# A change to a kernel

A Trainium2 kernel in Tile. Each change is traced through the code before it is run; then its result is given, and at the end why.

## The inputs

From the reference program:

~~~python
D_MODEL = 1024
BATCH = 1
SEQ = 256
DEPTH = 1
HEAD_DIM = 64
MEM_LEN = 256
NORM_EPS = 1e-6
NEG = -1e30
SCALE = HEAD_DIM ** -0.5
A_HEADS = 4
A_CONFIGS = ((128, 1), (512, 4), (2048, 16))
B_HEADS = 4
SB_BLOCK = 128
C_HEADS = 4
C_KV_HEADS = 2
C_WINDOW = 128
D_HEADS = 4
MOBA_BLOCK = 256
MOBA_TOPK = 3
MOBA_QCHUNK = 16
BAND_BLOCK = 128
REL_BUCKETS = 32
REL_MAX_DIST = 2048
A_BIAS_LO = 0
C_BIAS_LO = A_HEADS
D_BIAS_LO = A_HEADS + C_HEADS
REL_HEADS = A_HEADS + C_HEADS + D_HEADS
X_HEADS = 4
X_HEAD_DIM = 64
X_W = X_HEADS * X_HEAD_DIM
X_SCALE = X_HEAD_DIM ** -0.5
D_FF = 4 * D_MODEL
A_W = A_HEADS * HEAD_DIM
B_W = B_HEADS * HEAD_DIM
C_QW = C_HEADS * HEAD_DIM
C_KVW = C_KV_HEADS * HEAD_DIM
D_W = D_HEADS * HEAD_DIM
IN_WIDTH = 3 * A_W + 3 * B_W + C_QW + 2 * C_KVW + 3 * D_W
MIX_WIDTH = A_W + B_W + C_QW + D_W
kernel_name = "hybrid_dilated_stickbreak_swa_moba_block"
_drawn_inputs = setup_inputs
def setup_inputs(seed: int = 0) -> dict:
    key = jax.random.key(seed)
    ks = jax.random.split(key, 17)
    f32 = jnp.float32
    def nrm(k, shape, scale):
        return jax.random.normal(k, shape, f32) * scale
    def gain(k, shape):
        return 1.0 + 0.02 * jax.random.normal(k, shape, f32)
    return {
        "x": nrm(ks[0], (BATCH, SEQ, D_MODEL), 1.0),
        "mem": nrm(ks[1], (BATCH, MEM_LEN, D_MODEL), 1.0),
        "rel_table": nrm(ks[2], (REL_BUCKETS, REL_HEADS), 0.5),
        "g_mix": gain(ks[3], (DEPTH, D_MODEL)),
        "w_in": nrm(ks[4], (DEPTH, D_MODEL, IN_WIDTH), D_MODEL ** -0.5),
        "g_group": gain(ks[5], (DEPTH, MIX_WIDTH)),
        "sinks": nrm(ks[6], (DEPTH, C_HEADS), 0.5),
        "w_out": nrm(ks[7], (DEPTH, MIX_WIDTH, D_MODEL), MIX_WIDTH ** -0.5),
        "g_cross": gain(ks[8], (DEPTH, D_MODEL)),
        "g_mem": gain(ks[9], (DEPTH, D_MODEL)),
        "w_xq": nrm(ks[10], (DEPTH, D_MODEL, X_W), D_MODEL ** -0.5),
        "w_xkv": nrm(ks[11], (DEPTH, D_MODEL, 2 * X_W), D_MODEL ** -0.5),
        "w_xo": nrm(ks[12], (DEPTH, X_W, D_MODEL), X_W ** -0.5),
        "g_mlp": gain(ks[13], (DEPTH, D_MODEL)),
        "w_up": nrm(ks[14], (DEPTH, D_MODEL, D_FF), D_MODEL ** -0.5),
        "w_down": nrm(ks[15], (DEPTH, D_FF, D_MODEL), D_FF ** -0.5),
        "g_final": gain(ks[16], (D_MODEL,)),
    }
def setup_inputs(seed=0):
    import zlib
    import numpy as np
    out = dict(_drawn_inputs(seed))
    spreads = {}
    factors = {'g_group': 3.573,
     'sinks': 8.0,
     'g_cross': 8.0,
     'g_mem': 8.0,
     'g_mlp': 9.764,
     'g_final': 8.136}
    for name, (base, spread) in spreads.items():
        noise = np.random.default_rng([zlib.crc32(name.encode()), seed]).standard_normal(out[name].shape)
        drawn = base * np.exp(spread * noise) if base else spread * noise
        out[name] = __import__('jax').numpy.asarray(drawn.astype(out[name].dtype))
    for name, factor in factors.items():
        out[name] = (out[name] * factor).astype(out[name].dtype)
    return out
~~~

## The kernel

This version passes the check below.

~~~python
import math
from contextlib import ExitStack
import numpy as np
import concourse.bass as bass
import concourse.tile as tile
from concourse import mybir
from concourse.masks import make_identity
from concourse._compat import with_exitstack
F32 = mybir.dt.float32
F32R = mybir.dt.float32r
BF16 = mybir.dt.bfloat16
AF = mybir.ActivationFunctionType
ALU = mybir.AluOpType
PSUM = bass.MemoryType.PSUM
P = 128
S = 256
D = 1024
KB = D // P
FF = 4096
E = 64
EPS = 1e-6
RAW = 5
SPL = 5
SPL2 = 3
NPRE = 2
WARM = 8
LAST = 2
BIG = 1e30
STRIP = 384
NROW = 13
def _constants():
    d = np.arange(STRIP) - 127
    n = np.maximum(d, 0)
    nf = np.maximum(n, 1).astype(np.float32)
    large = 16 + (np.log(nf / np.float32(16)) / np.float32(math.log(2048 / 16)) * np.float32(16)).astype(np.int32)
    bucket = np.where(n < 16, n, np.minimum(large, 31))
    onehot = np.zeros((32, STRIP), np.float32)
    cols = np.arange(STRIP)[d >= 0]
    onehot[bucket[cols], cols] = -1.0
    cnt = ((d >= 0) & (d <= 128)).astype(np.int64) + ((d >= 0) & (d % 4 == 0)) + ((d >= 0) & (d % 16 == 0))
    mask = np.zeros((NROW, STRIP), np.float32)
    mask[0:4] = np.where(cnt > 0, -np.log(np.maximum(cnt, 1)), BIG)
    mask[4:8] = np.where((d >= 0) & (d < 128), 0.0, BIG)
    mask[8:12] = np.where(d >= 0, 0.0, BIG)
    mask[12] = np.where(d > 0, 0.0, BIG)
    return onehot, mask
class Order:
    def __init__(self):
        self.now = 0.0
        self.ready = {}
    def signal(self, key, latency):
        self.ready[key] = self.now + latency
    def run(self, streams, until=None):
        while True:
            live = [s for s in streams if not s["done"]]
            if not live or (until is not None and all(k in self.ready for k in until)):
                return
            for s in live:
                key = s["key"]
                s["at"] = max(s["time"], self.ready.get(key, math.inf)) if key is not None else s["time"]
            s = next((s for s in live if s["at"] <= self.now), None)
            if s is None:
                s = min(live, key=lambda s: s["at"])
                assert s["at"] < math.inf, [(s["name"], s["key"]) for s in live]
                self.now = s["at"]
            s["key"] = None
            try:
                got = next(s["gen"])
            except StopIteration:
                s["done"] = True
                continue
            if isinstance(got, tuple) and not isinstance(got[0], str):
                self.now += got[0]
                s["time"] = self.now + got[1]
            else:
                s["key"] = got
def stream(name, gen):
    return {"name": name, "gen": gen, "time": 0.0, "key": None, "done": False}
@with_exitstack
def trunk(ctx: ExitStack, tc: tile.TileContext, a: dict, out: bass.AP):
    nc = tc.nc
    ctx.enter_context(tc.manual_schedule(engines={mybir.EngineType.PE}))
    const = ctx.enter_context(tc.tile_pool(name="const", bufs=1))
    wp = ctx.enter_context(tc.tile_pool(name="wp", bufs=SPL))
    big = ctx.enter_context(tc.tile_pool(name="big", bufs=2))
    work = ctx.enter_context(tc.tile_pool(name="work", bufs=2))
    small = ctx.enter_context(tc.tile_pool(name="small", bufs=4))
    dram = ctx.enter_context(tc.tile_pool(name="dram", bufs=1, space=bass.MemoryType.DRAM))
    ps = ctx.enter_context(tc.tile_pool(name="ps", bufs=4, space=PSUM))
    nc.scalar.preload_act_table_set("natural_log_exp_and_others")
    def row(ap, p=P):
        return bass.AP(tensor=ap.tensor, offset=ap.offset, ap=[[0, p], [1, ap.shape[-1]]])
    w_in, w_out = a["w_in"][0], a["w_out"][0]
    w_xq, w_xkv, w_xo = a["w_xq"][0], a["w_xkv"][0], a["w_xo"][0]
    w_up, w_down = a["w_up"][0], a["w_down"][0]
    def cols(w, c0, n=256):
        return w.rearrange("(kb p) c -> p kb c", p=P)[:, :, c0:c0 + n]
    def rows(w, r0, n=256):
        return w[r0:r0 + n, :].rearrange("(rb p) c -> p rb c", p=P)
    units = {}
    for i, n in enumerate(("aq", "ak", "av", "bq", "bk", "bv", "cq", "ckv", "dq", "dk", "dv")):
        units[n] = cols(w_in, 256 * i)
    for i in range(4):
        units["out", i] = rows(w_out, 256 * i)
    units["xk"], units["xv"], units["xq"], units["xo"] = cols(w_xkv, 0), cols(w_xkv, 256), cols(w_xq, 0), rows(w_xo, 0)
    for i in range(16):
        units["up", i], units["down", i] = cols(w_up, 256 * i), rows(w_down, 256 * i)
    first = ["av", "aq", "ak", "bq", "bk", "bv", "cq", "ckv", "dq", "dk", "dv",
             ("out", 0), ("out", 1), ("out", 2), ("out", 3), "xk", "xq", "xv", "xo"]
    mlp = [("up", i) for i in range(NPRE + 1)]
    for i in range(16):
        mlp += [("down", i)] + ([("up", i + NPRE + 1)] if i + NPRE + 1 < 16 else [])
    order = first + mlp
    assert sorted(map(str, order)) == sorted(map(str, units))
    pos = {u: i for i, u in enumerate(order)}
    halves = [(u, i) for u in order for i in range(2)]
    raw, split = {}, {}
    pools = {"split": wp, "limit": 2 * len(first), "ahead": SPL - 2}
    def fetch(i):
        for j in range(len(raw), min(i + 1, len(halves))):
            u, part = halves[j]
            n, c = units[u].shape[1] // 2, units[u].shape[2]
            raw[j] = wp.tile([P, n, c], F32, tag="raw", name="raw", bufs=RAW)
            nc.sync.dma_start(raw[j], units[u][:, part * n:(part + 1) * n])
    def do_split(i):
        for j in range(len(split), min(i + 1, len(halves), pools["limit"])):
            fetch(j + RAW - 1)
            pool = wp if j < 2 * len(first) or j % (SPL + SPL2) < SPL else pools["split"]
            shp = list(raw[j].shape)
            hi = pool.tile(shp, F32R, tag="whi", name="whi")
            lo = pool.tile(shp, F32R, tag="wlo", name="wlo")
            if halves[j][0] == "cq":
                for r in range(2):
                    src = raw[j].rearrange("p k (g r e) -> p k r g e", g=2, r=2)[:, :, r]
                    hv, lv = (z[:, :, r * P:(r + 1) * P].rearrange("p k (g e) -> p k g e", g=2) for z in (hi, lo))
                    nc.scalar.activation(hv, src, AF.Copy)
                    nc.vector.tensor_sub(lv, src, hv.bitcast(F32))
            else:
                nc.scalar.activation(hi, raw[j], AF.Copy)
                nc.vector.tensor_sub(lo, raw[j], hi.bitcast(F32))
            split[j] = (hi, lo)
    class Unit:
        def __init__(self, u):
            self.i, self.n = 2 * pos[u], units[u].shape[1] // 2
        def __call__(self, k, sl=slice(None)):
            j = self.i + k // self.n
            do_split(j + pools["ahead"])
            return tuple(z[:, k % self.n, sl] for z in split[j])
    g_mix = const.tile([KB, P], F32, name="g_mix")
    nc.scalar.dma_start(g_mix, a["g_mix"][0].rearrange("(k p) -> k p", p=P))
    xt = [big.tile([P, D], F32, tag="x", name="x") for _ in range(2)]
    nc.sync.dma_start(xt[0], a["x"][0, 0:P, :])
    fetch(1)
    nc.sync.dma_start(xt[1], a["x"][0, P:S, :])
    ident = const.tile([P, P], F32, name="ident")
    make_identity(nc, ident)
    mhalf = const.tile([P, 1], F32, name="mhalf")
    nc.gpsimd.memset(mhalf, -0.5)
    warm = const.tile([P, 512], BF16, name="warm")
    nc.vector.memset(warm, 0.0)
    gain = {}
    def load_gain(name):
        gain[name] = big.tile([P, D], F32, tag="gain", name=name, bufs=3)
        nc.sync.dma_start(gain[name], row(a[name]))
    attn_ctx = ExitStack()
    attn = attn_ctx.enter_context(tc.tile_pool(name="attn", bufs=2))
    scratch = attn.tile([P, 4, S], F32, tag="w1", name="scratch", bufs=1).rearrange("p h s -> p (h s)")
    onehot, smask = scratch[0:32, 0:STRIP], scratch[0:NROW, STRIP:2 * STRIP]
    nc.gpsimd.dma_start(onehot, a["onehot"])
    rel = const.tile([32, NROW], F32, name="rel")
    nc.gpsimd.memset(rel, 0.0)
    nc.gpsimd.dma_start(rel[:, 0:12], a["rel_table"])
    nc.gpsimd.dma_start(smask, a["smask"])
    sink = const.tile([P, 4], F32, name="sink")
    nc.gpsimd.dma_start(sink, row(a["sinks"]))
    nsink = const.tile([P, 4], F32, name="nsink")
    def pst(shape, name):
        return ps.tile(shape, F32, tag="ps", name=name)
    def acct(shape, name):
        return ps.tile(shape, F32, tag="acc", name=name)
    def rstd_of(ssq, n):
        v = small.tile([P, 1], F32, tag="var", name="var")
        nc.vector.tensor_scalar(v, ssq, 1.0 / n, EPS, op0=ALU.mult, op1=ALU.add)
        r = small.tile([P, 1], F32, tag="rstd", name="rstd", bufs=8)
        nc.gpsimd.tensor_tensor(r, v, mhalf, op=ALU.pow)
        return r
    def rstd_row(src):
        n = src.shape[1]
        sq = work.tile([P, D], BF16, tag="sq", name="sq", bufs=1)
        ssq = small.tile([P, 1], F32, tag="ssq", name="ssq")
        nc.scalar.activation(sq[:, 0:n], src, AF.Square, accum_out=ssq)
        return rstd_of(ssq, n)
    def split_to(hi, lo, src):
        nc.scalar.activation(hi, src, AF.Copy)
        nc.vector.tensor_sub(lo, src, hi.bitcast(F32))
    def transpose4(h, hi, lo, t, k0, n):
        pt = pst([P, 4, P], "pt")
        for k in range(n):
            nc.tensor.transpose(pt[:, k, :], h[:, k * P:(k + 1) * P], ident)
        sl = (slice(None), slice(k0, k0 + n), slice(t * P, (t + 1) * P))
        split_to(hi[sl], lo[sl], pt[:, :n, :])
    def pair(tag, name, n=KB, bufs=None):
        return tuple(big.tile([P, n, S], F32R, tag=tag + x, name=name + x, bufs=bufs) for x in ("hi", "lo"))
    def mm3(dst, l, r, start, stop):
        (lh, ll), (rh, rl) = l, r
        nc.tensor.matmul(dst, lh, rh, start=start, stop=False)
        nc.tensor.matmul(dst, lh, rl, start=False, stop=False)
        nc.tensor.matmul(dst, ll, rh, start=False, stop=stop)
    def blk(hT, k, sl=slice(None)):
        return hT[0][:, k, sl], hT[1][:, k, sl]
    def tsl(t):
        return slice(t * P, (t + 1) * P)
    def proj_T(dst, w, i, hT):
        for k in range(KB):
            mm3(dst, w(k, tsl(i)), blk(hT, k), k == 0, k == KB - 1)
            yield 0.33, 0
    def proj(dst, w, hT, t):
        for k in range(KB):
            mm3(dst, blk(hT, k, tsl(t)), w(k), k == 0, k == KB - 1)
            yield 0.33, 0
    order_ = Order()
    signal = order_.signal
    h1 = pair("hT", "h1")
    gT = const.tile([P, KB], F32, name="gT")
    pw = pst([P, 512], "warm")
    for _ in range(WARM):
        nc.tensor.matmul(pw, warm[:, 0:P], warm, start=True, stop=True)
    pg = pst([P, KB], "pg")
    nc.tensor.transpose(pg, g_mix, ident[0:KB, 0:KB])
    nc.vector.tensor_copy(gT, pg)
    r1 = []
    xT = []
    for t in range(2):
        xT.append(work.tile([P, KB, P], F32, tag="h", name="xT"))
        for n in range(2):
            ks = slice(4 * n, 4 * n + 4)
            pt = pst([P, 4, P], "pt")
            for k in range(4):
                nc.tensor.transpose(pt[:, k, :], xt[t][:, tsl(4 * n + k)], ident)
            nc.vector.tensor_tensor(xT[t][:, ks, :], pt, gT[:, ks, None].to_broadcast([P, 4, P]), op=ALU.mult)
            split_to(h1[0][:, ks, tsl(t)], h1[1][:, ks, tsl(t)], xT[t][:, ks, :])
        if t == 0:
            do_split(1)
        r1.append(rstd_row(xt[t]))
    rq = const.tile([P, S], F32, name="rq")
    rk = const.tile([P, S], F32, name="rk")
    def spread_rstd():
        pr = pst([P, 2, P], "pr")
        for t in range(2):
            nc.tensor.transpose(pr[:, t, :], r1[t].to_broadcast([P, P]), ident)
        nc.scalar.activation(rk, pr.rearrange("p a b -> p (a b)"), AF.Copy)
        nc.scalar.activation(rq, pr.rearrange("p a b -> p (a b)"), AF.Copy, scale=-0.125)
    bias = attn.tile([P, NROW, S], F32, tag="bias", name="bias", bufs=1)
    def make_bias():
        nc.vector.tensor_scalar(nsink, sink, -1.0, None, op0=ALU.mult)
        pstrip = pst([P, 512], "pstrip")
        nc.tensor.matmul(pstrip[:NROW, :STRIP], rel, onehot, start=True, stop=True)
        nc.vector.tensor_add(smask, pstrip[:NROW, :STRIP], smask)
        dstrip = dram.tile([NROW, STRIP], F32, name="dstrip")
        nc.gpsimd.dma_start(dstrip, smask)
        toe = bass.AP(tensor=dstrip.tensor, offset=dstrip.offset, ap=[[1, P], [STRIP, NROW], [1, S]])
        nc.gpsimd.dma_start(bias, toe)
    qkv = {}
    yT = [pair("yT", "yT", 2, bufs=5) for _ in range(4)]
    def proj_q(u):
        w = Unit(u)
        pq = acct([P, 2, S], "pq")
        for i in range(2):
            yield from proj_T(pq[:, i, :], w, i, h1)
        q = work.tile([P, 2, S], F32, tag="q", name="q")
        nc.vector.tensor_tensor(q, pq, rq[:, None, :].to_broadcast([P, 2, S]), op=ALU.mult)
        return q
    def proj_k(u):
        w = Unit(u)
        pk = acct([P, 2, S], "pk")
        for i in range(2):
            yield from proj_T(pk[:, i, :], w, i, h1)
        k = attn.tile([P, 2, S], F32, tag="k", name="k")
        nc.vector.tensor_tensor(k, pk, rk[:, None, :].to_broadcast([P, 2, S]), op=ALU.mult)
        return k
    def new_v(n):
        v = attn.tile([P, 2, n, E + 1], F32, tag=f"v{n}", name="v", bufs=2 if n == 4 else 1)
        nc.gpsimd.memset(v[:, :, :, E:E + 1], 1.0)
        return v
    def proj_v(u):
        w = Unit(u)
        v = new_v(4)
        for t in range(2):
            pv = acct([P, 4, E], "pv")
            if u == "av":
                for n in range(2):
                    for p in ((0, 0), (1, 0), (0, 1)):
                        for k in range(4 * n, 4 * n + 4):
                            nc.tensor.matmul(pv, h1[p[0]][:, k, tsl(t)], w(k)[p[1]],
                                             start=k == 0 and p == (0, 0), stop=k == KB - 1 and p == (0, 1))
                yield 2.6, 0
            else:
                yield from proj(pv, w, h1, t)
            nc.scalar.activation(v[:, t, :, 0:E], pv, AF.Copy, scale=r1[t])
        return v
    def projections():
        for gi, n in enumerate("abcd"):
            if gi == 0:
                v = yield from proj_v("av")
                spread_rstd()
                make_bias()
                yield 0.8, 0
                load_gain("g_group")
            q = yield from proj_q(n + "q")
            if gi == 2:
                k = yield from proj_k("ckv")
                v = new_v(2)
                yield 0, 1.0
                pt = pst([P, 4, P], "pt")
                for t in range(2):
                    nc.tensor.transpose(pt[:, t, :], k[:, 1, tsl(t)], ident)
                for t in range(2):
                    nc.scalar.activation(v[:, t, :, 0:E], pt[:, t, :].rearrange("p (g e) -> p g e", g=2), AF.Copy)
                yield 0.22, 0
            else:
                k = yield from proj_k(n + "k")
                if gi:
                    v = yield from proj_v(n + "v")
            qkv[gi] = (q, k, v)
            signal(("qkv", gi), 1.0)
            if gi == 1:
                load_mem()
            if gi == 2:
                mem_norm()
        yield from mem_T()
    def own(h):
        return h // 2, h // 2, h % 2
    def grouped(h):
        return h % 2, 0, h // 2
    def transpose_probs(w, t, pool):
        res = []
        if t == 0:
            pt = pst([P, 4, P], "pt")
            for h in range(4):
                nc.tensor.transpose(pt[:, h, :], w[:, h, :], ident)
            s0 = pool.tile([P, 4, P], F32, tag="pT0", name="pT0")
            nc.vector.tensor_copy(s0, pt)
            return [[s0[:, h, :]] for h in range(4)]
        for g in range(2):
            pt = pst([P, 2, 2, P], "pt")
            for h in range(2):
                for j in range(2):
                    nc.tensor.transpose(pt[:, h, j, :], w[:, 2 * g + h, tsl(j)], ident)
            s1 = pool.tile([P, 2, 2, P], F32, tag="pT1", name="pT1", bufs=3)
            nc.vector.tensor_copy(s1, pt)
            res += [[s1[:, h, 0, :], s1[:, h, 1, :]] for h in range(2)]
        return res
    def attend(gi, t):
        yield ("qkv", gi)
        q, k, v = qkv[gi]
        place = grouped if gi == 2 else own
        row0 = 4 * min(gi, 1) if gi < 3 else 8
        n = (t + 1) * P
        pz = [pst([P, 2, n], "pz") for _ in range(2)]
        for h in range(4):
            qi, ki, half = place(h)
            hs = slice(half * E, half * E + E)
            nc.tensor.matmul(pz[half][:, qi, :], q[hs, qi, tsl(t)], k[hs, ki, 0:n], start=True, stop=True)
        w = attn.tile([P, 4, n], F32, tag=f"w{t}", name="w", bufs=1)
        extra = None
        if gi == 1:
            c = attn.tile([P, 4, n], F32, tag=f"c{t}", name="c", bufs=1)
            mb = bias[:, 12, 0:n][:, None, ::-1].to_broadcast([P, 2, n])
            for half in range(2):
                wh, ch = w[:, half::2], c[:, half::2]
                nc.vector.tensor_tensor(wh, pz[half], mb, op=ALU.add)
                nc.vector.tensor_scalar(ch, wh, -30.0, None, op0=ALU.max)
                nc.scalar.activation(ch, ch, AF.Exp, scale=-1.0)
                nc.scalar.activation(ch, ch, AF.Ln, bias=1.0)
                nc.vector.scalar_tensor_tensor(ch, wh, -1.0, ch, op0=ALU.mult, op1=ALU.max)
                for h in range(2):
                    nc.vector.tensor_tensor_scan(ch[:, h, ::-1], ch[:, h, ::-1], ch[:, h, ::-1], 0.0,
                                                 op0=ALU.add, op1=ALU.bypass)
                nc.vector.tensor_tensor(ch, wh, ch, op=ALU.add)
                nc.scalar.activation(wh, ch, AF.Exp, scale=-1.0)
        else:
            nm = small.tile([P, 4], F32, tag="nm", name="nm")
            for h in range(4):
                qi, _, half = place(h)
                init = nsink[:, h:h + 1] if gi == 2 else 3.0e38
                nc.vector.tensor_tensor_reduce(out=w[:, h, :], in0=pz[half][:, qi, :],
                                               in1=bias[:, row0 + h, 0:n][:, ::-1], op0=ALU.add, op1=ALU.min,
                                               scale=1.0, scalar=init, accum_out=nm[:, h:h + 1])
                nc.scalar.activation(w[:, h, :], w[:, h, :], AF.Exp, bias=nm[:, h:h + 1], scale=-1.0)
            if gi == 2:
                extra = small.tile([P, 4], F32, tag="extra", name="extra")
                nc.vector.tensor_add(extra, nm, sink)
                nc.scalar.activation(extra, extra, AF.Exp)
        yield 0.87 * (t + 1), (6.0 + 7.0 * t) if gi == 1 else 3.0 + 1.5 * t
        pT = transpose_probs(w, t, attn)
        yield 0.44 * (t + 1), 1.5
        py = pst([P, 4, E + 1], "py")
        for h in range(4):
            for j, b in enumerate(pT[h]):
                nc.tensor.matmul(py[:, h, :], b, v[:, j, h // 2 if gi == 2 else h, :], start=j == 0, stop=j == t)
        y = work.tile([P, 4, E], F32, tag="y", name="y")
        if gi == 1:
            nc.vector.tensor_copy(y, py[:, :, 0:E])
        else:
            rd = small.tile([P, 4], F32, tag="rd", name="rd")
            if extra is None:
                nc.vector.reciprocal(rd, py[:, :, E])
            else:
                nc.vector.tensor_add(extra, py[:, :, E], extra)
                nc.vector.reciprocal(rd, extra)
            nc.vector.tensor_tensor(y, py[:, :, 0:E], rd[:, :, None].to_broadcast([P, 4, E]), op=ALU.mult)
        yf = y.rearrange("p h e -> p (h e)")
        r = rstd_row(yf)
        yn = work.tile([P, 256], F32, tag="yn", name="yn")
        nc.vector.scalar_tensor_tensor(yn, yf, r, gain["g_group"][:, gi * 256:(gi + 1) * 256],
                                       op0=ALU.mult, op1=ALU.mult)
        yield 0.8 * (t + 1), 4.0
        transpose4(yn, *yT[gi], t, 0, 2)
        signal(("yT", gi, t), 1.5)
        yield 0.22, 0
    mt = []
    kxT = const.tile([P, 2, S], F32, name="kxT")
    vx = const.tile([P, 2, 4, E + 1], F32, name="vx")
    nc.gpsimd.memset(vx[:, :, :, E:E + 1], 1.0)
    mT = []
    def load_mem():
        load_gain("g_mem")
        load_gain("g_cross")
        for t in range(2):
            mt.append(work.tile([P, D], F32, tag="h", name="mem"))
            nc.sync.dma_start(mt[t], a["mem"][0, tsl(t), :])
    def mem_norm():
        mT.extend(pair("hT", "mT"))
        for t in range(2):
            r = rstd_row(mt[t])
            nc.vector.scalar_tensor_tensor(mt[t], mt[t], r, gain["g_mem"], op0=ALU.mult, op1=ALU.mult)
    def mem_T():
        for t in range(2):
            for n in range(2):
                transpose4(mt[t][:, n * 512:(n + 1) * 512], *mT, t, 4 * n, 4)
                yield 0.44, 0.5
        signal("mT", 1.0)
    def mem_kv():
        yield "mT"
        w = Unit("xk")
        pk = pst([P, 2, S], "pk")
        for i in range(2):
            yield from proj_T(pk[:, i, :], w, i, mT)
        nc.vector.tensor_copy(kxT, pk)
        signal("kxT", 1.0)
        w = Unit("xv")
        for t in range(2):
            pv = pst([P, 4, E], "pv")
            yield from proj(pv, w, mT, t)
            nc.scalar.activation(vx[:, t, :, 0:E], pv, AF.Copy)
        signal("vx", 1.0)
    pacc = {}
    def out_part(gi, t):
        w = Unit(("out", gi))
        if gi == 0:
            pacc["out", t] = [acct([P, 512], "pacc") for n in range(2)]
        for n in range(2):
            for j in range(2):
                kb = 2 * gi + j
                mm3(pacc["out", t][n], blk(yT[gi], j, tsl(t)), w(j, slice(n * 512, (n + 1) * 512)), kb == 0, kb == KB - 1)
                yield 0.65, 0
    def fillers():
        yield from projections()
        for gi in range(3):
            for t in range(2):
                yield ("yT", gi, t)
                yield from out_part(gi, t)
                signal(("out", gi, t), 0)
    def last_out(t):
        yield ("yT", 3, t)
        yield ("out", 2, t)
        yield from out_part(3, t)
        signal(("x1", t), 0.2)
    h2 = []
    h3 = []
    oT = pair("yT", "oT", 2, bufs=5)
    r3 = {}
    late = {}
    def add_gain_T(acc, x, g, hT, t):
        h = work.tile([P, D], F32, tag="h", name="h")
        for n in range(2):
            ns = slice(n * 512, (n + 1) * 512)
            nc.vector.tensor_add(x[:, ns], acc[n], x[:, ns])
            nc.vector.tensor_mul(h[:, ns], x[:, ns], g[:, ns])
        r = rstd_row(x)
        yield 0, 1.6
        for n in range(2):
            transpose4(h[:, n * 512:(n + 1) * 512], *hT, t, 4 * n, 4)
            yield 0.44, 0.6
        yield 0, 1.0
        return r
    def cross(t):
        yield ("x1", t)
        if not h2:
            h2.extend(pair("hT", "h2"))
        r2 = yield from add_gain_T(pacc["out", t], xt[t], gain["g_cross"], h2, t)
        w = Unit("xq")
        pq = pst([P, 4, P], "pq")
        for k in range(KB):
            mm3(pq[:, 0:2, :], blk(h2, k, tsl(t)), w(k), k == 0, k == KB - 1)
        rs = small.tile([P, 1], F32, tag="rs", name="rs")
        nc.vector.tensor_scalar(rs, r2, -0.125, None, op0=ALU.mult)
        q2 = work.tile([P, 2, P], F32, tag="yn", name="q2")
        nc.scalar.activation(q2, pq[:, 0:2, :], AF.Copy, scale=rs)
        yield 2.6, 1.0
        pt = pst([P, 4, P], "pt")
        for i in range(2):
            nc.tensor.transpose(pt[:, i, :], q2[:, i, :], ident)
        q2T = work.tile([P, 2, P], F32, tag="y", name="q2T")
        nc.vector.tensor_copy(q2T, pt[:, 0:2, :])
        yield 0.22, 0.8
        yield "kxT"
        w1 = late["pool"].tile([P, 4, S], F32, tag="w1", name="w1", bufs=2)
        nm = small.tile([P, 4], F32, tag="nm", name="nm")
        for half in range(2):
            pz = pst([P, 2, S], "pz")
            hs = slice(half * E, half * E + E)
            for g in range(2):
                nc.tensor.matmul(pz[:, g, :], q2T[hs, g, :], kxT[hs, g, :], start=True, stop=True)
            nc.vector.tensor_reduce(nm[:, half::2], pz, axis=mybir.AxisListType.X, op=ALU.min)
            for g in range(2):
                h = 2 * g + half
                nc.scalar.activation(w1[:, h, :], pz[:, g, :], AF.Exp, bias=nm[:, h:h + 1], scale=-1.0)
        yield 1.73, 2.6
        pT = transpose_probs(w1, 1, late["pool"])
        yield 0.87, 1.6
        yield "vx"
        py = pst([P, 4, E + 1], "py")
        for h in range(4):
            for j in range(2):
                nc.tensor.matmul(py[:, h, :], pT[h][j], vx[:, j, h, :], start=j == 0, stop=j == 1)
        rd = small.tile([P, 4], F32, tag="rd", name="rd")
        nc.vector.reciprocal(rd, py[:, :, E])
        o = work.tile([P, 4, E], F32, tag="y", name="o")
        nc.vector.tensor_tensor(o, py[:, :, 0:E], rd[:, :, None].to_broadcast([P, 4, E]), op=ALU.mult)
        yield 1.6, 1.0
        transpose4(o.rearrange("p h e -> p (h e)"), *oT, t, 0, 2)
        yield 0.22, 1.2
        w = Unit("xo")
        acc = [acct([P, 512], "pacc") for n in range(2)]
        for n in range(2):
            for j in range(2):
                mm3(acc[n], blk(oT, j, tsl(t)), w(j, slice(n * 512, (n + 1) * 512)), j == 0, j == 1)
        yield 2.6, 0.2
        if not h3:
            h3.extend(pair("hT", "h3"))
        r = yield from add_gain_T(acc, xt[t], gain["g_mlp"], h3, t)
        r3[t] = small.tile([P, 1], F32, tag="rr", name="rr")
        nc.vector.tensor_mul(r3[t], r, r)
        signal(("h3", t), 0)
    hid = {}
    macc = []
    def hidden():
        return pair("yT", "hid", 2, bufs=5)
    def up_rows(i, t):
        w = Unit(("up", i))
        if t == 0:
            hid[i] = hidden()
        pu = pst([P, 2, P], "pu")
        for k in range(KB):
            mm3(pu, blk(h3, k, tsl(t)), w(k), k == 0, k == KB - 1)
            yield 0.33, 0
        r = work.tile([P, 2, P], F32, tag="yn", name="r")
        nc.scalar.activation(r, pu, AF.Relu)
        nc.vector.tensor_mul(r, r, r)
        signal(("r", i, t), 1.5)
        late["r", i, t] = r
    def up_rows_T(i, t):
        yield ("r", i, t)
        transpose4(late["r", i, t].rearrange("p a b -> p (a b)"), *hid[i], t, 0, 2)
        yield 0.22, 0
    def early_up(t):
        yield ("h3", t)
        for i in range(NPRE):
            yield from up_rows(i, t)
            if i:
                yield from up_rows_T(i - 1, t)
        yield from up_rows_T(NPRE - 1, t)
    def up(i):
        w = Unit(("up", i))
        pu = pst([P, 2, S], "pu")
        for j in range(2):
            for _ in proj_T(pu[:, j, :], w, j, h3):
                pass
        r = work.tile([P, 2, S], F32, tag="q", name="r")
        nc.scalar.activation(r, pu, AF.Relu)
        nc.vector.tensor_mul(r, r, r)
        hid[i] = hidden()
        split_to(*hid[i], r)
    def down(i, t, n):
        w = Unit(("down", i))
        for j in range(2):
            mm3(macc[t][n], blk(hid[i], j, tsl(t)), w(j, slice(n * 512, (n + 1) * 512)),
                i == 0 and j == 0, i == 15 and j == 1)
    fill = stream("fill", fillers())
    groups = [stream(f"attend{gi}{t}", attend(gi, t)) for gi in range(4) for t in range(2)]
    outs = [stream(f"out{t}", last_out(t)) for t in range(2)]
    order_.run(groups + outs + [fill], until=[("yT", gi, t) for gi in range(4) for t in range(2)])
    attn_ctx.close()
    late["pool"] = ctx.enter_context(tc.tile_pool(name="late", bufs=2))
    pools["split"] = ctx.enter_context(tc.tile_pool(name="wp2", bufs=SPL2))
    pools["limit"] = len(halves)
    load_gain("g_mlp")
    load_gain("g_final")
    order_.run([stream("cross0", cross(0)), stream("cross1", cross(1))] + outs + [fill]
               + [stream("early0", early_up(0)), stream("early1", early_up(1)), stream("mem", mem_kv())])
    pools["ahead"] = SPL + SPL2 - 3
    macc.extend([[acct([P, 512], "macc") for n in range(2)] for t in range(2)])
    for i in range(16):
        if i + NPRE < 16:
            up(i + NPRE)
        if i < 16 - LAST:
            for t in range(2):
                down(i, t, 0)
                down(i, t, 1)
    for t in range(2):
        o = work.tile([P, D], F32, tag="h", name="o")
        ssq = small.tile([P, 2], F32, tag="ssq2", name="ssq2")
        for n in range(2):
            for i in range(16 - LAST, 16):
                down(i, t, n)
            ns = slice(n * 512, (n + 1) * 512)
            nc.vector.scalar_tensor_tensor(xt[t][:, ns], macc[t][n], r3[t], xt[t][:, ns], op0=ALU.mult, op1=ALU.add)
            sq = work.tile([P, D], BF16, tag="sq", name="sq", bufs=1)
            nc.scalar.activation(sq[:, ns], xt[t][:, ns], AF.Square, accum_out=ssq[:, n:n + 1])
            nc.vector.tensor_mul(o[:, ns], xt[t][:, ns], gain["g_final"][:, ns])
        tot = small.tile([P, 1], F32, tag="ssq", name="ssq")
        nc.vector.tensor_add(tot, ssq[:, 0:1], ssq[:, 1:2])
        r = rstd_of(tot, D)
        nc.vector.tensor_scalar(o[:, 0:512], o[:, 0:512], r, None, op0=ALU.mult)
        nc.sync.dma_start(out[0, tsl(t), 0:512], o[:, 0:512])
        nc.scalar.activation(o[:, 512:D], o[:, 512:D], AF.Copy, scale=r)
        nc.scalar.dma_start(out[0, tsl(t), 512:D], o[:, 512:D])
_INS = ["x", "mem", "rel_table", "g_mix", "w_in", "g_group", "sinks", "w_out", "g_cross", "g_mem",
        "w_xq", "w_xkv", "w_xo", "g_mlp", "w_up", "w_down", "g_final"]
def kernel(**inputs):
    import concourse.bacc as _bacc
    from concourse.bass_utils import run_bass_kernel_spmd as _run
    nc = _bacc.Bacc("TRN2", target_bir_lowering=False, num_devices=1)
    host = {n: np.ascontiguousarray(np.asarray(inputs[n])) for n in _INS}
    host["onehot"], host["smask"] = _constants()
    arrays, args = {}, {}
    for n, v in host.items():
        arrays[f"in_{n}_dram"] = v
        args[n] = nc.dram_tensor(f"in_{n}_dram", v.shape, mybir.dt.from_np(v.dtype), kind="ExternalInput").ap()
    out = nc.dram_tensor("out_0_dram", (1, S, D), F32, kind="ExternalOutput").ap()
    with tile.TileContext(nc) as tc:
        trunk(tc, args, out)
    r = _run(nc, [arrays], core_ids=[0])
    return r.results[0]["out_0_dram"]
~~~

## The check

Each version is built for the chip and then run in the instruction-level simulator with its race detector on. The run must end, and the outputs must be finite and agree with the reference within bounds. A version can fail by a data race, a semaphore race, a deadlock, NaN or inf, wrong values, a read of memory that it has not written, or a refusal by the build. The simulator fills memory that was never written with NaN and refuses most reads of bytes that still belong to an earlier tile. Tile gives a tile its slot at its first write; tiles of one tag take their slots in the order in which the code first writes them, while other ready work may be reordered; a deadlock over slots is found when the kernel is built.

## Change 1, to the kernel above

~~~diff
--- before.py
+++ after.py
@@ -79,7 +79,7 @@
 @with_exitstack
 def trunk(ctx: ExitStack, tc: tile.TileContext, a: dict, out: bass.AP):
     nc = tc.nc
-    ctx.enter_context(tc.manual_schedule(engines={mybir.EngineType.PE}))
+    ctx.enter_context(tc.manual_schedule(engines={mybir.EngineType.PE, mybir.EngineType.Activation, mybir.EngineType.DVE}))
     const = ctx.enter_context(tc.tile_pool(name="const", bufs=1))
     wp = ctx.enter_context(tc.tile_pool(name="wp", bufs=SPL))
     big = ctx.enter_context(tc.tile_pool(name="big", bufs=2))
~~~

### Trace

1. The diff has one hunk. `manual_schedule(engines={...PE})` becomes PE, Activation and DVE. No buffer, bank, tag, shape or index changes. What changes is that the instructions of ScalarE and VectorE now keep the order in which the code creates them. GpSimd and the DMA queue of `nc.sync` are as before.

2. Are data or semaphore races possible? Dependencies still come from tile accesses, and the code holds no hand-written wait. Operands and legality are unchanged, and so is the space: every `tile` call and `bufs` is identical. These places close.

3. What remains is slots. A first write that waits for a slot now holds back everything behind it on ACT or DVE. The question is whether any tile is written, in code order, before the last read of the tile it replaces, with later ACT work needed to reach that read.

4. Ordinary weight walk: `whi`/`wlo` have 5 slots and `"ahead": SPL - 2` is 3. In `proj_q("aq")`, halves 2 and 3, `do_split` goes to 5 and then 6. Split 5 replaces 0 and split 6 replaces 1, both of `av`. `proj_v("av")` is already fully emitted, so these waits point backward in code order. A single stream closes: half j+1 writes j+4, which replaces j-1 of the finished unit.

5. Several streams share this sequence late on. Positions: `out`3 is 14 (halves 28, 29), `xk` is 15 (30, 31), `xq` is 16 (32, 33), `xv` is 17 (34, 35), `xo` is 18 (36, 37). Indices below 38 all use `wp`, so while the halves are released in order split j replaces j-5.

6. `xq` is called by `cross(t)`. Its first half runs `do_split(35)`, its second `do_split(36)`. Split 35 replaces 30, the first half of `xk`, and split 36 comes behind it. Is `xk` finished by then? It is read in `mem_kv`, which stands last in the second `order_.run`, behind the crosses, `outs` and `fill`. `Order.run` takes the first live stream that is ready.

7. Running that list by hand: the first run stops once `("yT", 3, 1)` is signalled, and by a rough estimate some `out_part` work is left in `fill`. When `("out", 2, 0)` is signalled, `out0` precedes `fill` and emits four 0.65 steps. Then `("x1", 0)` comes with latency 0.2; `fill` emits one step of `out_part(2, 1)`, and `cross0` emits its adds and yields 1.6. `fill` takes the remaining three steps, 1.95.

8. `cross0` then transposes (0.44), waits 0.6 while `out1` takes a step, transposes again, and waits 1.0 while `out1` takes about two. Then `cross0` reaches `xq`, with `mem_kv` hardly begun or not begun. Had it begun somewhat earlier, `xk` still needs 16 steps of 0.33, about 5.3, and its second pass (`i` = 1) reads half 30 again.

9. In code order ACT now has: split 35 into slot of 30, split 36, then `nc.scalar.activation(q2, pq[:, 0:2, :], ...)`. PE has the `xq` matmuls, then, during `yield 2.6, 1.0`, the last step of `out1` and a few `xk` steps, then `nc.tensor.transpose(pt[:, i, :], q2[:, i, :], ident)`, and only afterwards the rest of `xk`.

10. Closing the loop: split 35 waits for release of 30, which needs the late `xk` matmuls; PE keeps those behind the `q2` transposes; they need `q2`; and `q2` sits behind split 35 on ACT. Before the change ACT could run `q2` while split 35 waited, since `xq` reads only 32 and 33.

11. Does the estimate of time in steps 7 and 8 matter? A second crossing of the same type may exist: `xv` runs `do_split(37)`, and split 37 can wait for a half of `xq`, also read by `cross(1)`. If `mem_kv` reaches `xv` before `cross1` prepares `h2` for t = 1, its `split_to` waits behind that split as well. So a different interleaving of the streams offers another cycle.

12. Weighing: steps 6 to 10 give a cycle over `whi`/`wlo` slots that follows from fixed orders on PE and ACT, found while building. Wrong values or races have no source. The residual doubt is the exact emission order, which rests on hand-run times. Forecast: deadlock at the build.

Verdict before the run: it deadlocks (chance of passing: 6 in 100).

### Result

The version deadlocked.

~~~text
DeadlockException: Deadlock detected!
Tile whi_1629 (needed by I-1631, InstActivation from kernel.py::139) is waiting for a slot of tag 'whi' (without tag= or offset=, a tile's tag is its name) of pool 'wp' (bufs=5); all of that tag's slots are held by whi_1525, whi_1540, whi_1549, whi_1617, whi_1623.
Tile raw_1645 (needed by I-1646, InstDMACopy from kernel.py::124) is waiting for a slot of tag 'raw' (without tag= or offset=, a tile's tag is its name) of pool 'wp' (bufs=5); all of that tag's slots are held by raw_1538, raw_1547, raw_1615, raw_1621, raw_1627.
If the tiles on a line above must be live at the same time, raise bufs= for their tag or give some of them another tag.
  line 652, in kernel: with tile.TileContext(nc) as tc:
~~~

## Trying a fix

Steps 6 to 10 found it: whi_1629, needed by I-1631, is split 35 asked for by `xq`; whi_1525 and whi_1540 are the unfinished `xk` halves 30 and 31. raw_1645 is raw 40, behind it. A lookahead of one lets `xq` stop at split 34.

~~~diff
--- before.py
+++ after.py
@@ -606,4 +606,5 @@
     pools["split"] = ctx.enter_context(tc.tile_pool(name="wp2", bufs=SPL2))
     pools["limit"] = len(halves)
+    pools["ahead"] = 1
     load_gain("g_mlp")
     load_gain("g_final")
~~~

Splits 33 and 34 follow every read of halves 28 and 29; 35 and 36 follow `xk`, 37 follows both `xq` calls, and early `up` stops at 42. No space is added, and the later lookahead of 5 starts with those units finished. The doubt is `pT1`: four tiles meet three slots before "vx", but the weights that the remaining `xv` matmuls need are split already, so that wait should end. Chance of passing: 85 in 100.

The patched version passed the check.

The pass shows that no slot wait in the patched code closes a cycle, the `pT1` one included. The patch, not run on a chip, cures the fault and keeps all three engines ordered. It gives up two halves of split-ahead throughout the second `order_.run`. Another place, untested, is the pool choice in `do_split`, which keeps every half below 38 out of `wp2`.

## Why change 1 failed

Ordering inside an engine is harmless to a slot wait only if the reads that free the slot can finish without later work of that engine. This follows from the five `wp` slots, the lookahead and the two engine orders. In the passing kernel the same split waited too, but neither Activation nor DVE was ordered, so the writes of `rs` and `q2` could run ahead of its `hi` and `lo`.

On a chip. The build stops while the instructions are being ordered, so no program exists and nothing reaches a chip.

The trace in hindsight. Steps 6, 7 and 10 decided it.

Step 8 is false at "transposes again, and waits 1.0", which leaves out a second wait of 0.6: `add_gain_T` yields `0.44, 0.6` twice, so `out1` takes one step in each gap and two in the 1.0 wait, four in all. The ids agree: the 53 from 1562 to 1614 have room for all 12 `out1` matmuls. Step 9's "the last step of `out1`" is therefore false: none remained, and `xk` work fills that gap along with the adds of `cross1`. The cycle stands. In the patch too, split 34 can take the slot of half 29 only once `out1` has read it.

The holders settle the doubt of step 12 about emission order: `mem_kv` had not begun. Step 11's second cycle was not run. In the patched version `xv` asks for nothing beyond split 36, so split 37 is left to `xo`.

To carry over. When an engine is put under manual order, check each pooled tile's slot wait on it: the reads that free the slot must not depend, directly or through other engines, on work queued behind that wait, above all where several streams share one slot sequence.
